# A change to a kernel

A Trainium2 kernel in raw Bass. Each change is traced through the code before it is run; then its result is given, and at the end why.

## The inputs

From the reference program:

~~~python
D_MODEL = 1024
BATCH = 1
SEQ = 1024
DEPTH = 1
HEAD_DIM = D_MODEL // 16
ATTN_HEADS = 6
ATTN_WIDTH = ATTN_HEADS * HEAD_DIM
ATTN_PATTERNS = ((128, 1), (512, 4), (2048, 16))
HEADS_PER_PATTERN = ATTN_HEADS // len(ATTN_PATTERNS)
CONV_GROUPS = 4
CONV_WIDTH = CONV_GROUPS * HEAD_DIM
CONV_TAPS = 31
LRU_HEADS = 6
LRU_WIDTH = LRU_HEADS * HEAD_DIM
LRU_CONV_TAPS = 4
LRU_C = 8.0
MIX_WIDTH = ATTN_WIDTH + CONV_WIDTH + LRU_WIDTH
D_FF = 4 * D_MODEL
RMS_EPS = 1e-6
LN_EPS = 1e-5
Q0 = 0
K0 = Q0 + ATTN_WIDTH
V0 = K0 + ATTN_WIDTH
CA0 = V0 + ATTN_WIDTH
CG0 = CA0 + CONV_WIDTH
LG0 = CG0 + CONV_WIDTH
LX0 = LG0 + LRU_WIDTH
IN_COLS = LX0 + LRU_WIDTH
DEPTH_2 = 2
N_META = 16
POOL_WIDTH = D_MODEL // 2
POOL_WINDOWS = (2, 4, 8, 16)
POOL_GROUPS = len(POOL_WINDOWS)
POOL_GROUP_DIM = POOL_WIDTH // POOL_GROUPS
N_HEADS = 8
QK_NOPE_DIM = 64
QK_ROPE_DIM = 32
QK_HEAD_DIM = QK_NOPE_DIM + QK_ROPE_DIM
V_HEAD_DIM = 64
MLA_WIDTH = N_HEADS * V_HEAD_DIM
KV_LORA_RANK = 256
def setup_inputs(seed=0):
    out = dict(first_inputs(seed))
    for name, value in second_inputs(seed + 1).items():
        if name != "x":
            out[name + "_2"] = value
    return out
def setup_inputs(seed=0):
    import zlib
    import numpy as np
    out = dict(_drawn_inputs(seed))
    spreads = {}
    factors = {'norm1_g': 5.015,
     'conv_dw_b': 4.877,
     'conv_ln_g': 7.251,
     'conv_ln_b': 8.0,
     'lru_ba': 8.0,
     'lru_bx': 8.0,
     'norm2_g': 3.235,
     'final_g': 2.85,
     'meta_tokens_2': 4.621,
     'norm_gain_2': 8.0,
     'pool_scale_2': 8.0,
     'q_a_norm_gain_2': 8.0,
     'kv_a_norm_gain_2': 8.0,
     'w_q_b_2': 2.707,
     'q_norm_gain_2': 8.0,
     'k_norm_gain_2': 8.0}
    for name, (base, spread) in spreads.items():
        noise = np.random.default_rng([zlib.crc32(name.encode()), seed]).standard_normal(out[name].shape)
        drawn = base * np.exp(spread * noise) if base else spread * noise
        out[name] = __import__('jax').numpy.asarray(drawn.astype(out[name].dtype))
    for name, factor in factors.items():
        out[name] = (out[name] * factor).astype(out[name].dtype)
    return out
~~~

## The kernel

This version passes the check below. Parts that the changes do not touch are left out, as marked.

~~~python
from contextlib import ExitStack
import numpy as np
import concourse.bass as bass
from concourse import mybir
F32 = mybir.dt.float32
F32R = mybir.dt.float32r
I32 = mybir.dt.int32
ALU = mybir.AluOpType
ACT = mybir.ActivationFunctionType
AX = mybir.AxisListType.X
P = 128
DM = 1024
KC = DM // P
T1 = 1024
META = 16
T2 = T1 + META
TP = 1044
TB = -(-TP // P)
# ... lines 19 to 24 stand in the diff
ATTN_HEADS, HD = 6, 64
PATTERNS = ((128, 1), (512, 4), (2048, 16))
CONV_TAPS, LRU_TAPS = 31, 4
DFF = 4096
FG = 4
GROUPS = DFF // P // FG
MH, NOPE, ROPE, VD = 8, 64, 32, 64
# ... lines 32 to 34 left out
UW = 1024
PARAM_COLS = {}
def _columns():
    at = 0
# ... lines 39 to 43 left out
        PARAM_COLS[name] = at
        at += n
    return at
NPARAM = _columns()
# ... lines 48 to 76 left out
    def step(self, k=1):
        self.n += k
    def value(self, back=0):
        n = self.n - back
        return n if self.reg is None else self.reg * self.per + n
    def wait(self, eng, back=0):
        if self.reg is None and self.n - back <= 0:
            return
        eng.wait_ge(self.sem, self.value(back))
class Loop:
    def __init__(self, reg, times, counts):
        self.times, self.counts = times, counts
        for c, per in counts:
            c.reg, c.per, c.start = reg, per, c.n
    def end(self):
        for c, per in self.counts:
            assert c.n - c.start == per, (c.sem, c.n - c.start, per)
            c.reg, c.n = None, c.start + per * self.times
UNITS_Z = 19
Z_BEFORE = 10
# ... lines 97 to 100 left out
def build(nc, xT, metaT, pos, params, consts, bands, lru_w, wstream, outT):
    with ExitStack() as ctx:
        def sem(name):
            return ctx.enter_context(nc.semaphore(name))
        start = -(-nc.sbuf_base // 64) * 64
        at = [start]
        def place(name, cols, dt=F32, offset=None):
# ... lines 108 to 113 left out
        X_, _ = place("residual", KC * TP)
# ... lines 115 to 119 left out
        C_, _ = place("shape_consts", NCONST)
        V_, _ = place("params", NPARAM)
        S_, _ = place("small", 64)
# ... lines 123 to 127 left out
        X, Ah, Al = chunks(X_, KC, TP), chunks(Ah_, KC, TP), chunks(Al_, KC, TP)
        Wraw, Wh, Wl = chunks(Wraw_, 2, UW), chunks(Wh_, 2, UW), chunks(Wl_, 2, UW)
        R, F, G = chunks(R_, NR, RW), chunks(F_, 8, RW), chunks(G_, 8, RW)
        ident, ones = C_[:, 0:128], C_[:, 128:256]
        ones96 = C_[:, 256:384]
        def param(name, i=0, rows=slice(0, P)):
            c = PARAM_COLS[name] + i
            return V_[rows, c:c + 1]
        PRING = 6
        QP = 3 * P
# ... lines 138 to 170 left out
        ENDS = [max(n for n in range(NB) if BLOCKS[n][0] == pc) for pc in range(NQP)]
# ... lines 172 to 201 left out
        acc = ctx.enter_context(nc.psum_tensor("acc", [P, 2, 3, 512], F32))
        aux = ctx.enter_context(nc.psum_tensor("aux", [P, 2, 512], F32))
        acc_q, acc_n = acc[:, 0, 0, :], acc[:, 0, 2, :]
        acc_s, acc_r = (acc[:, 1, 0, :], acc[:, 1, 1, :]), (acc[:, 0, 1, :], acc[:, 1, 2, :])
        spill_x = nc.dram_tensor("spill_x", (P, KC * TP), F32, kind="Internal").ap()
        spill_m = nc.dram_tensor("spill_m", (P, KC * TP), F32, kind="Internal").ap()
        spill_t = nc.dram_tensor("spill_t", (P, TP), F32, kind="Internal").ap()
        spill_g = nc.dram_tensor("spill_g", (P, KC * TP), F32, kind="Internal").ap()
        sems = {}
        for name in tuple(f"x_in{j}" for j in range(KC)) + tuple(f"reload{j}" for j in range(KC)) + (
# ... lines 212 to 225 left out
            "rough_ready", "rough_max", "max_ready", "max_turned", "max_row",
# ... lines 227 to 238 stand in the diff
                ("norm", 1, 0, 3), ("norm", 1, 3, 8), ("norm", 2, 0, 8)),
# ... lines 240 to 243 left out
        def acc_view(s, pieces, rows=slice(0, P)):
# ... lines 245 to 281 left out
                    pool.wait_ge(sems["unit_done"], n - 1)
# ... lines 283 to 289 left out
                        pool.wait_ge(sems["unit_done"], i * 2 + (s - 1))
# ... lines 291 to 313 left out
        def _(pe):
# ... lines 315 to 320 left out
            def take(s):
                free[s].wait(pe)
                free[s].step()
            def take_aux(s):
                aux_free[s].wait(pe)
                aux_free[s].step()
# ... lines 327 to 354 left out
            def wide_two(pieces, arrive, ws):
                for s in range(2):
                    unit.step()
                    unit_hi.step()
                    take(s)
                for k in range(KC):
                    pe.wait_ge(arrive[0], arrive[1] + k + 1)
                    for s in range(2):
                        if k == 0:
                            pe.wait_ge(unit.sem, unit.value(1 - s))
                        ins = chunk_products(s, ws[s], 0, k, k, P, Ah, Al, pieces, k == 0, k == KC - 1)
                        if k == KC - 1:
                            ins.then_inc(sems["unit_done"], 1)
# ... lines 368 to 383 left out
                        ins.then_inc(sems["unit_done"], 1)
            def wide_last(ks, ws):
                for s, i in led_pair():
# ... lines 387 to 391 left out
                    if i == KC - 1:
                        ins.then_inc(sems["unit_done"], 1)
                    elif s == 1:
                        ins.then_inc(sems["a_used"], 1)
            def next_unit():
                unit.step()
                unit_hi.step()
                pe.wait_ge(unit_hi.sem, unit_hi.value())
            def await_low():
                pe.wait_ge(unit.sem, unit.value())
# ... lines 402 to 462 stand in the diff
                pe.wait_ge(sems["sum_ready"], c["sum_ready"].value())
                n, w = pieces
                for p in range(n):
                    ins = nc.tensor.matmul(acc[:, s, p, 0:w], ones, squares[:, p * w:p * w + w],
                                           start=True, stop=True)
                ins.then_inc(ready[s], 1)
# ... lines 469 to 471 left out
            wide_two(PIECES1, (sems["a_ready"], a0), (0, 1))
            with pe.Fori(0, Z_BEFORE // 2 - 1) as i:
                loop = Loop(i, Z_BEFORE // 2 - 1, [(unit, 2), (unit_hi, 2), (free[0], 1), (free[1], 1)])
# ... lines 475 to 518 left out
            for g in range(3):
# ... lines 520 to 526 left out
                for j in range(2):
                    for b in range(2):
                        scores(g, j, b)
                    for b in range(2):
# ... lines 531 to 554 left out
                        ins.then_inc(ready[b], 1)
                        c["to_pe"].step()
                        pe.wait_ge(sems["to_pe"], c["to_pe"].value())
                        take_aux(0)
                        nc.tensor.matmul(aux[64 * j:64 * j + 64, 0, :], ones[:, 0:64], DG[:, 0:512],
                                         start=True, stop=True).then_inc(aux_ready[0], 1)
# ... lines 561 to 572 stand in the diff
                        if j == 0 and s == 0:
                            c["f_ready"].step(FG)
# ... lines 575 to 587 stand in the diff
                u = [ws0]
# ... lines 589 to 602 stand in the diff
                    c["f_ready"].step()
                    pe.wait_ge(sems["f_ready"], c["f_ready"].value())
                    matrix(j % 2, w, j * 128, [j], P, G, G[:, 4:8, :], PIECES2, None,
                           None if j < 3 else sems["unit_done"])
# ... lines 607 to 616 left out
                               None if s == 0 else sems["unit_done"])
# ... lines 618 to 639 left out
                            pe.wait_ge(sems["a_ready"], a_count + j + 1)
# ... lines 641 to 654 left out
                            pe.wait_ge(sems["a_ready"], a_count + j + 3)
# ... lines 656 to 819 left out
                for j in range(4):
                    next_unit()
                    w = ws()
                    for s in range(2):
                        if j == 0 and s == 0:
                            c["f_ready"].step(4)
                        matrix(s, w, s * 512, range(4), P, Fy[0], Fy[1], PIECES2,
                               c["f_ready"] if j == 0 and s == 0 else None,
                               None if s == 0 else sems["unit_done"])
                wide_led(PIECES2, (sems["a_ready"], a_count), (ws(), ws()))
                for j in range(2, KC - 2):
                    wide(j % 2, ws(), PIECES2)
                if l == LAYERS - 1:
# ... lines 833 to 839 stand in the diff
        def _(act):
            c = counts()
            free = (c["free0"], c["free1"])
            ready = (c["ready0"], c["ready1"])
            aux_free = (c["aux_free0"], c["aux_free1"])
            aux_ready = (c["aux_ready0"], c["aux_ready1"])
            unit = c["unit_done"]
            def do(ins, name="act_step"):
                ins.then_inc(sems[name], 1)
                c[name].step()
            def after(name="act_step"):
                c[name].wait(act)
            def await_unit(s):
                unit.step()
                act.wait_ge(unit.sem, unit.value())
            def await_ready(s):
                ready[s].step()
                act.wait_ge(ready[s].sem, ready[s].value())
            def release(ins, s):
                do(ins, f"free{s}")
            def copy(out, in_, scale=1.0):
                return nc.scalar.activation(out, in_, ACT.Copy, scale=scale)
# ... lines 862 to 869 left out
            def norm_scale(width, pieces, s, rs, dim, n):
                await_ready(s)
                release(nc.scalar.activation(cut(rs, pieces), acc_view(s, pieces), ACT.Ln,
                                             scale=1.0 / dim, bias=eps_col(1e-6, P)), s)
                after(f"free{s}")
                do(nc.scalar.activation(rs[:, 0:width], rs[:, 0:width], ACT.Exp, scale=-0.5), "rs_ready")
            def norm_stats(src, n, width, pieces, s, slots, rs, dim, eps, arrive):
                for j in range(n):
# ... lines 878 to 893 stand in the diff
                                c["piece_free"].step()
# ... lines 895 to 916 stand in the diff
            for j in range(KC):
                act.dma_start(X[:, j, META:T2], xT[P * j:P * j + P, :]).then_inc(sems[f"x_in{j}"], 16)
# ... lines 919 to 921 left out
            act.wait_ge(sems["to_act"], c["to_act"].value())
# ... lines 923 to 930 left out
            def recurrent_gates(j):
                if j:
                    c["to_act"].step()
                    act.wait_ge(sems["to_act"], c["to_act"].value())
                await_ready(0)
                release(nc.scalar.activation(cut(X[:, 0, :], PIECES1), acc_view(0, PIECES1), ACT.Sigmoid,
                                             bias=param("lbx", j)), 0)
# ... lines 938 to 943 left out
                act.wait_ge(sems["to_act"], c["to_act"].value())
# ... lines 945 to 948 left out
                act.wait_ge(sems["to_act"], c["to_act"].value())
# ... lines 950 to 997 left out
                act.wait_ge(sems["to_act"], c["to_act"].value())
                do(nc.scalar.activation(R[:, 2 + j, 0:T1], X[:, 2 + j, 0:T1], ACT.Sigmoid), "to_dve")
            log_and_exp()
            act.wait_ge(sems["a_ready"], 8 + 3)
# ... lines 1002 to 1015 left out
                        act.wait_ge(sems["to_act"], c["to_act"].value())
# ... lines 1017 to 1047 left out
            act.wait_ge(sems["to_act"], c["to_act"].value())
# ... lines 1049 to 1053 left out
            act.wait_ge(sems["to_act"], c["to_act"].value())
# ... lines 1055 to 1062 left out
            for j in range(KC - 2):
                updated(j % 2)
                square(X[:, j, META:T2], j, [t[:, 0:T1] for t in SQ])
                if j == 4:
                    c["to_act"].step()
                    act.wait_ge(sems["to_act"], c["to_act"].value())
                    do(nc.scalar.activation(R[:, 16, 0:TP], R[:, 16, 0:TP], ACT.Sin))
                    after()
                    rot = slice(ROPE, 2 * ROPE)
                    do(nc.scalar.activation(R[rot, 16, 0:TP], R[rot, 17, 0:TP], ACT.Sin,
                                            scale=param("sign", 0, rot)))
# ... lines 1074 to 1123 stand in the diff
                                            ACT.Sigmoid), "to_dve")
# ... lines 1125 to 1291 left out
                for j in range(4):
                    unit.step()
# ... lines 1294 to 1300 stand in the diff
                if last:
                    for j in range(KC):
                        updated(j % 2)
                        act.dma_start(outT[P * j:P * j + P, :], X[:, j, META:T2]).then_inc(sems["stored"], 16)
                    act.wait_ge(sems["stored"], 16 * KC)
        @block.vector
        def _(dve):
            c = counts()
            free = (c["free0"], c["free1"])
            ready = (c["ready0"], c["ready1"])
            aux_free = (c["aux_free0"], c["aux_free1"])
# ... lines 1312 to 1314 left out
            def do(ins, name="dve_step"):
                ins.then_inc(sems[name], 1)
                c[name].step()
                c[name].wait(dve)
            def await_unit():
                unit.step()
                dve.wait_ge(unit.sem, unit.value())
            def await_ready(s):
                ready[s].step()
                dve.wait_ge(ready[s].sem, ready[s].value())
            def await_free(s):
                free[s].step()
                free[s].wait(dve)
            def from_act():
                c["to_dve"].step()
                dve.wait_ge(sems["to_dve"], c["to_dve"].value())
# ... lines 1331 to 1371 stand in the diff
            def add_square(j, n, slots, cols, last="sum_ready"):
                c["sq_ready"].step()
                if j == 0:
                    return
                dve.wait_ge(sems["sq_ready"], c["sq_ready"].value())
                total = slots[0][:, cols]
                do(vec.tensor_tensor(total, total, slots[1 + j % 2][:, cols], ALU.add),
                   last if j == n - 1 else "sq_free" if j <= n - 3 else "dve_step")
            def normalise(n, src, gain, rs, y, width):
                c["rs_ready"].step()
                dve.wait_ge(sems["rs_ready"], c["rs_ready"].value())
                for j in range(n):
                    do(vec.scalar_tensor_tensor(y[:, 0:width], src(j), param(gain, j), rs[:, 0:width],
                                                ALU.mult, ALU.mult))
# ... lines 1386 to 1391 stand in the diff
            from_act()
            do(vec.tensor_tensor(S_[:, 9:12], S_[:, 9:12], S_[:, 6:9], ALU.add))
            do(vec.tensor_scalar_mul(S_[:, 9:12], S_[:, 9:12], 8.0))
# ... lines 1395 to 1438 left out
                do(vec.tensor_scalar(X[:, 1, full], X[:, 7, full], S_[:, 9 + j:10 + j], None, ALU.mult), "to_act")
# ... lines 1440 to 1476 left out
            dve.wait_ge(sems["rs_ready"], c["rs_ready"].value())
# ... lines 1478 to 1558 left out
            do(vec.tensor_tensor(top, top, R[:, 5, full], ALU.add), "to_act")
# ... lines 1560 to 1564 left out
            def add_to_residual(j, s, pieces, c0, width):
                x = X[:, j, c0:c0 + width].rearrange("p (a b) -> p a b", a=pieces[0])
                do(vec.tensor_tensor(x, acc_view(s, pieces), x, ALU.add), f"free{s}")
# ... lines 1568 to 1588 left out
                do(vec.tensor_scalar(cs, ang, pi, -pi, ALU.min, ALU.max), "to_act")
            dve.wait_ge(sems["xre_in"], 16)
            for j in range(KC - 2):
                await_unit()
# ... lines 1593 to 1599 left out
# ... lines 1600 to 1614 stand in the diff
                    else:
# ... lines 1616 to 1646 stand in the diff
                    u = R[:, g, :]
                    bufs = (X_[:, 4 * TP:4 * TP + 1060], X_[:, 6 * TP:6 * TP + 1060])
                    cur, first = u, 0
# ... lines 1650 to 1694 left out
                dve.wait_ge(sems["t_in"], 16 * (l + 1))
# ... lines 1696 to 1715 left out
                    dve.wait_ge(sems["rs_ready"], c["rs_ready"].value())
# ... lines 1717 to 1735 left out
                do(vec.tensor_copy(S_[:, 40:41], S_[:, 60:61]), "to_act")
# ... lines 1737 to 1848 left out
                do(vec.tensor_copy(S_[:, 40:41], S_[:, 60:61]), "to_act")
                for j in range(2, 4):
                    split(X[:, j, :], Fy[0][:, j, wide], Fy[1][:, j, wide], "f_ready")
                do(vec.tensor_copy(S_[:, 40:41], S_[:, 60:61]), "to_act")
# ... lines 1853 to 1862 left out
                    do(vec.tensor_tensor(y, y, X[:, j, :], ALU.add), "to_act")
# ... lines 1864 to 1882 left out
        at = 0
# ... lines 1884 to 1894 left out
    cols = [cg, cg + P, ca, ca + P] + [lx + P * j for j in range(3)] + [lg + P * j for j in range(3)]
# ... lines 1896 to 1902 left out
    up, down = rows(w["w_up"][0]), rows(w["w_down"][0])
# ... lines 1904 to 2009 left out
~~~

## The check

Each version is built for the chip and then run in the instruction-level simulator with its race detector on. The run must end, and the outputs must be finite and agree with the reference within bounds. A version can fail by a data race, a semaphore race, a deadlock, NaN or inf, wrong values, a read of memory that it has not written, or a refusal by the build. The simulator fills memory that was never written with NaN and refuses most reads of bytes that still belong to an earlier tile.

## Change 1, to the kernel above

~~~diff
--- before.py
+++ after.py
@@ -19,6 +19,13 @@
 LAYERS = 2
 PIECES1 = (2, 512)
 PIECES2 = (3, 348)
+CUTS1 = (META, META + 512, T2)
+CUTS2 = (0, 348, 696, TP)
+CUTS_MID = (META, 348, 696, T2)
+def own_columns(p, cuts):
+    off = META if cuts == CUTS1 else 0
+    return cuts[p] - off, cuts[p + 1] - off
+EPS = 1e-6
 RW = 1060
 NR = 19
 NEG = -1e30
@@ -227,12 +234,16 @@
             "s_ready", "p_in",
             "piece_done", "piece_free", "piece_squared", "piece_total", "piece_summed", "piece_scale",
             "piece_y", "piece_hi", "piece_lo",
+            "gain_squared", "gain_root", "meta_squared", "meta_summed", "meta_scale", "weighed", "plain",
+            "weighed_free", "plain_free", "x1_squared", "x1_total", "x1_summed", "x1_scale", "x1_done",
             "pv_done", "pv_ready0", "pv_ready1", "inv_ready", "inv_used", "av_free0", "av_free1",
         ):
             sems[name] = sem(name)
         block = ctx.enter_context(nc.Block())
         SQ = (R[:, 8, :], R[:, 9, :], R[:, 12, :])
         SQL = ((R[:, 6, :], R[:, 3, :], R[:, 2, :]), (R[:, 7, :], R[:, 1, :], R[:, 0, :]))
+        SPILL_ORDER = (2, 4, 5, 6, 7, 0, 1, 3)
+        SPILLED = (16 * KC, 16 * KC + 16)
         NORM_ORDER = {
             2: (("add", 0), ("norm", 0, 0, 4), ("add", 1), ("norm", 0, 4, 6), ("norm", 0, 6, 8), ("norm", 1, 0, 8)),
             3: (("add", 0), ("norm", 0, 0, 3), ("add", 1), ("norm", 0, 3, 5), ("norm", 0, 5, 8), ("add", 2),
@@ -402,61 +413,106 @@
             def wide(s, ws, pieces, arrive=None, ks=range(KC), m=P):
                 next_unit()
                 matrix(s, ws, 0, ks, m, Ah, Al, pieces, arrive, sems["unit_done"])
-            def sum_piece(p, w):
+            def sum_piece(p, cuts):
+                a, b = own_columns(p, cuts)
                 c["piece_total"].step()
                 pe.wait_ge(sems["piece_total"], c["piece_total"].value())
                 if p >= 2:
                     pe.wait_ge(sems["piece_scale"], c["piece_total"].value() - 2)
-                nc.tensor.matmul(aux[:, p % 2, 0:w], ones, R[:, 8, p * w:p * w + w], start=True,
+                nc.tensor.matmul(aux[:, p % 2, 0:b - a], ones, R[:, 8, a:b], start=True,
                                  stop=True).then_inc(sems["piece_summed"], 1)
-            def piece_products(s, ws, p, w, k, first, end):
-                for t, (wt, x) in enumerate(((Wh, Ah), (Wh, Al), (Wl, Ah))):
+            def piece_products(s, ws, p, w, k, first, end, parts=(0, 1, 2)):
+                pairs = ((Wh, Ah), (Wh, Al), (Wl, Ah))
+                for t in parts:
+                    wt, x = pairs[t]
                     ins = nc.tensor.matmul(acc[:, s, p, 0:w], wt[:, ws, k * P:k * P + P],
                                            x[:, k, p * w:p * w + w], start=(first and t == 0), stop=(end and t == 2))
                 return ins
-            def close_two(ws, pieces):
+            def close_two(ws, pieces, cuts):
                 n, w = pieces
                 for p in range(n):
                     for s in range(2):
                         if p == 0:
                             next_unit()
+                            take(s)
+                            for k in range(KC):
+                                piece_products(s, ws[s], p, w, k, k == 0, False, (0, 1))
                             await_low()
+                            for k in range(KC):
+                                ins = piece_products(s, ws[s], p, w, k, False, k == KC - 1, (2,))
+                            ins.then_inc(sems["piece_done"], 1)
+                        else:
+                            for k in range(KC):
+                                ins = piece_products(s, ws[s], p, w, k, k == 0, k == KC - 1)
+                                if k == KC - 1:
+                                    ins.then_inc(sems["piece_done" if p < n - 1 else "unit_done"], 1)
+                                if s == 0 and k == 4:
+                                    sum_piece(p - 1, cuts)
+            def close_down(ws, cuts):
+                n = len(cuts) - 1
+                next_unit()
+                await_low()
+                pairs = ((Wh, F), (Wh, F[:, 4:8, :]), (Wl, F))
+                for p in range(n):
+                    a, b = cuts[p] - META, cuts[p + 1] - META
+                    for s in range(2):
+                        if p == 0:
                             take(s)
-                        for k in range(KC):
-                            ins = piece_products(s, ws[s], p, w, k, k == 0, k == KC - 1)
-                            if k == KC - 1:
-                                ins.then_inc(sems["piece_done" if p < n - 1 else "unit_done"], 1)
-                            if p and s == 0 and k == 4:
-                                sum_piece(p - 1, w)
-            def open_two(ws, pieces):
+                        for k in range(FG):
+                            for t, (wt, x) in enumerate(pairs):
+                                ins = nc.tensor.matmul(acc[:, s, p, 0:b - a],
+                                                       wt[:, ws, s * 512 + k * P:s * 512 + k * P + P], x[:, k, a:b],
+                                                       start=(k == 0 and t == 0), stop=(k == FG - 1 and t == 2))
+                            if k == FG - 1:
+                                if p < n - 1:
+                                    ins.then_inc(sems["piece_done"], 1)
+                                else:
+                                    ins.then_inc(ready[0] if s == 0 else sems["unit_done"], 1)
+                            if p and s == 1 and k == 1:
+                                sum_piece(p - 1, cuts)
+            def open_two(ws, pieces, cuts):
                 n, w = pieces
                 lo0 = c["piece_lo"].n
                 free0 = c["piece_free"].n
                 c["piece_lo"].step(n * KC)
                 c["piece_free"].step(2 * (n - 1))
-                for p in range(n):
-                    ahead = 4 if p == 0 else 0
-                    at = 0
-                    for j in range(KC + ahead):
-                        for s, k in ((0, j), (1, j - ahead)):
-                            if not 0 <= k < KC:
-                                continue
+                ahead = 4
+                def begin(p, s):
+                    if p < n - 1:
+                        pe.wait_ge(sems["piece_free"], free0 + 2 * p + s + 1)
+                    else:
+                        take(s)
+                def arrived(p, k):
+                    pe.wait_ge(sems["piece_lo"], lo0 + KC * p + k + 1)
+                next_unit()
+                begin(0, 0)
+                for k in range(ahead):
+                    arrived(0, k)
+                    piece_products(0, ws[0], 0, w, k, k == 0, False, (0, 1))
+                await_low()
+                for k in range(ahead):
+                    piece_products(0, ws[0], 0, w, k, False, False, (2,))
+                sum_piece(n - 1, cuts)
+                next_unit()
+                begin(0, 1)
+                for k in range(KC):
+                    if k + ahead < KC:
+                        arrived(0, k + ahead)
+                        piece_products(0, ws[0], 0, w, k + ahead, False, k + ahead == KC - 1)
+                    piece_products(1, ws[1], 0, w, k, k == 0, False, (0, 1))
+                await_low()
+                for k in range(KC):
+                    piece_products(1, ws[1], 0, w, k, False, k == KC - 1, (2,))
+                for p in range(1, n):
+                    for k in range(KC):
+                        for s in range(2):
                             if k == 0:
-                                if p == 0:
-                                    next_unit()
-                                    await_low()
-                                if p < n - 1:
-                                    pe.wait_ge(sems["piece_free"], free0 + 2 * p + s + 1)
-                                else:
-                                    take(s)
+                                begin(p, s)
                             if s == 0:
-                                pe.wait_ge(sems["piece_lo"], lo0 + KC * p + k + 1)
+                                arrived(p, k)
                             ins = piece_products(s, ws[s], p, w, k, k == 0, k == KC - 1)
                             if p == n - 1 and k == KC - 1:
                                 ins.then_inc(sems["unit_done"], 1)
-                            at += 1
-                            if p == 0 and at == 8:
-                                sum_piece(n - 1, w)
             def norm_sum(s, pieces, squares):
                 take(s)
                 c["sum_ready"].step()
@@ -561,12 +617,12 @@
             wide_two(PIECES1, (sems["a_ready"], 8), (1, 0))
             for j in range(2, KC - 2):
                 wide(j % 2, (j + 1) % 2, PIECES1)
-            close_two((1, 0), PIECES1)
-            open_two((1, 0), PIECES1)
-            def expand_group(first):
+            close_two((1, 0), PIECES1, CUTS1)
+            open_two((1, 0), PIECES1, CUTS1)
+            def expand_group(first=False, last=False):
                 for j in range(2 if first else 0, FG):
                     wide(j % 2, (j + 1) % 2, PIECES1)
-                for j in range(4):
+                for j in range(3 if last else 4):
                     next_unit()
                     ws = (j + 1) % 2
                     for s in range(2):
@@ -575,13 +631,22 @@
                         matrix(s, ws, s * 512, range(4), P, F, F[:, 4:8, :], PIECES1,
                                c["f_ready"] if j == 0 and s == 0 else None,
                                None if s == 0 else sems["unit_done"])
-            expand_group(True)
-            with pe.Fori(0, GROUPS - 1) as i:
-                loop = Loop(i, GROUPS - 1, [(unit, FG + 4), (unit_hi, FG + 4), (free[0], FG // 2 + 4),
+            expand_group(first=True)
+            with pe.Fori(0, GROUPS - 2) as i:
+                loop = Loop(i, GROUPS - 2, [(unit, FG + 4), (unit_hi, FG + 4), (free[0], FG // 2 + 4),
                                             (free[1], FG // 2 + 4), (c["f_ready"], FG)])
-                expand_group(False)
+                expand_group()
                 loop.end()
-            norm_sum(0, PIECES1, R[:, 8, :])
+            expand_group(last=True)
+            for t in range(KC):
+                if t == 0:
+                    pe.wait_ge(sems["meta_squared"], 1)
+                    take_aux(1)
+                ins = nc.tensor.matmul(aux[:, 1, 0:META], ones, R[:, 17, META * t:META * t + META],
+                                       start=(t == 0), stop=(t == KC - 1))
+            ins.then_inc(sems["meta_summed"], 1)
+            aux_free[1].wait(pe)
+            close_down(0, CUTS_MID)
             a_count = 16
             ws0 = N_UNITS1 % 2
             for l in range(LAYERS):
@@ -589,14 +654,16 @@
                 def ws():
                     u[0] ^= 1
                     return u[0] ^ 1
-                if l == 0:
-                    norm_sum(0, PIECES2, R[:, 8, :])
-                    wide_two(PIECES2, (sems["a_ready"], a_count), (ws(), ws()))
-                    a_count += 8
-                else:
-                    open_two((ws(), ws()), PIECES2)
+                open_two((ws(), ws()), PIECES2, CUTS_MID if l == 0 else CUTS2)
                 for j in range(2, 8):
                     wide(j % 2, ws(), PIECES2)
+                    if l == 0 and j == 2:
+                        pe.wait_ge(sems["x1_total"], 1)
+                        for p in range(2):
+                            take_aux(p)
+                            ins = nc.tensor.matmul(aux[:, p, :], ones, R[:, 16, CUTS1[p]:CUTS1[p + 1]],
+                                                   start=True, stop=True)
+                        ins.then_inc(sems["x1_summed"], 1)
                 next_unit()
                 w = ws()
                 for j in range(4):
@@ -833,7 +900,7 @@
                     for j in range(KC - 2, KC):
                         wide(j % 2, ws(), PIECES2)
                 else:
-                    close_two((ws(), ws()), PIECES2)
+                    close_two((ws(), ws()), PIECES2, CUTS2)
                 a_count += 8
                 ws0 = u[0]
         @block.scalar
@@ -878,16 +945,20 @@
                     arrive(j)
                     square(src(j), j, [t[:, 0:width] for t in slots])
                 norm_scale(width, pieces, s, rs, dim, n)
-            def norm_pieces(x0, pieces):
-                n, w = pieces
+            def norm_pieces(cuts, root=None):
+                n = len(cuts) - 1
+                if root is None:
+                    unit.step(2)
+                else:
+                    unit.step()
+                    ready[0].step()
                 for s in range(2):
-                    unit.step()
                     free[s].step()
                 sq = (R[:, 9, :], R[:, 12, :])
                 y = (R[:, 11, :], R[:, 18, :])
                 for at, step in enumerate(NORM_ORDER[n]):
                     p = step[1]
-                    cols = slice(p * w, p * w + w)
+                    cols, own = slice(cuts[p], cuts[p + 1]), slice(*own_columns(p, cuts))
                     if step[0] == "add":
                         for s in range(2):
                             if p < n - 1:
@@ -895,22 +966,24 @@
                                 c["piece_free"].wait(act)
                             else:
                                 free[s].wait(act)
-                            do(nc.scalar.activation(sq[s][:, cols], X[:, KC - 2 + s, x0 + p * w:x0 + p * w + w],
-                                                    ACT.Square), "piece_squared")
+                            do(nc.scalar.activation(sq[s][:, own], X[:, KC - 2 + s, cols], ACT.Square,
+                                                    scale=1.0 if root is None else root(KC - 2 + s)),
+                               "piece_squared")
                     else:
                         for j in range(step[2], step[3]):
                             c["piece_y"].step()
                             act.wait_ge(sems["piece_y"], c["piece_y"].value())
-                            do(copy(Ah[:, j, cols], y[j % 2][:, cols]), "piece_hi")
+                            do(copy(Ah[:, j, own], y[j % 2][:, own]), "piece_hi")
                     if at in NORM_SCALE_AFTER[n]:
                         p = NORM_SCALE_AFTER[n].index(at)
-                        cols = slice(p * w, p * w + w)
+                        own = slice(*own_columns(p, cuts))
                         c["piece_summed"].step()
                         act.wait_ge(sems["piece_summed"], c["piece_summed"].value())
-                        do(nc.scalar.activation(R[:, 10, cols], aux[:, p % 2, 0:w], ACT.Ln, scale=1.0 / DM,
-                                                bias=eps_col(1e-6, P)))
+                        do(nc.scalar.activation(R[:, 10, own], aux[:, p % 2, 0:cuts[p + 1] - cuts[p]], ACT.Ln,
+                                                scale=1.0 / DM,
+                                                bias=eps_col(EPS, P) if root is None else S_[:, 59:60]))
                         after()
-                        do(nc.scalar.activation(R[:, 10, cols], R[:, 10, cols], ACT.Exp, scale=-0.5), "piece_scale")
+                        do(nc.scalar.activation(R[:, 10, own], R[:, 10, own], ACT.Exp, scale=-0.5), "piece_scale")
             def eps_col(eps, rows):
                 col = 60 if eps == 1e-6 else 61
                 return S_[0:rows, col:col + 1]
@@ -1074,50 +1147,93 @@
                     after()
                     act.dma_start(spill_t, R[:, 16, 0:TP]).then_inc(sems["t_spilled"], 16)
                     log_and_exp()
-            norm_pieces(META, PIECES1)
+            norm_pieces(CUTS1)
             act.dma_start(X[:, :, 0:META], metaT.rearrange("(c p) t -> p c t", p=P)).then_inc(sems["meta_in"], 16)
-            with act.Fori(0, GROUPS) as i:
-                loop = Loop(i, GROUPS, [(unit, FG + 4), (free[0], FG // 2 + 4), (free[1], FG // 2 + 4),
-                                        (ready[0], 4)])
+            def rectify():
                 for j in range(FG):
                     s = j % 2
                     await_unit(s)
                     release(nc.scalar.activation(cut(R[:, 12 + j, :], PIECES1), acc_view(s, PIECES1),
                                                  ACT.Relu), s)
+            with act.Fori(0, GROUPS - 1) as i:
+                loop = Loop(i, GROUPS - 1, [(unit, FG + 4), (free[0], FG // 2 + 4), (free[1], FG // 2 + 4),
+                                            (ready[0], 4)])
+                rectify()
                 unit.step(4)
                 ready[0].step(4)
                 free[0].step(4)
                 free[1].step(4)
                 loop.end()
-            def both_free():
-                for s in range(2):
-                    free[s].wait(act)
+            act.wait_ge(sems["meta_in"], 16)
+            act.wait_ge(sems["gain_squared"], 1)
             log_and_exp()
-            both_free()
-            norm_stats(lambda j: X[:, j, META:T2], KC, T1, PIECES1, 0, SQ, R[:, 10, :],
-                       DM, 1e-6, lambda j: None)
+            do(nc.scalar.activation(S_[:, 0:8], S_[:, 0:8], ACT.Ln, bias=eps_col(EPS, P)))
+            after()
+            do(nc.scalar.activation(S_[:, 0:8], S_[:, 0:8], ACT.Exp, scale=0.5), "gain_root")
+            do(nc.scalar.activation(R[:, 17, 0:KC * META].rearrange("p (c t) -> p c t", c=KC), X[:, :, 0:META],
+                                    ACT.Square), "meta_squared")
+            rectify()
+            act.wait_ge(sems["meta_summed"], 1)
+            do(nc.scalar.activation(R[:, 17, 128:128 + META], aux[:, 1, 0:META], ACT.Ln, scale=1.0 / DM,
+                                    bias=eps_col(EPS, P)), "aux_free1")
+            c["aux_free1"].wait(act)
+            do(nc.scalar.activation(R[:, 17, 128:128 + META], R[:, 17, 128:128 + META], ACT.Exp, scale=-0.5),
+               "meta_scale")
+            def gain_root(j):
+                return S_[:, j:j + 1]
+            mid = slice(META, T2)
+            act.wait_ge(sems["gain_root"], 1)
+            for j in range(KC - 2):
+                s = j % 2
+                if s:
+                    unit.step()
+                else:
+                    ready[0].step()
+                free[s].step()
+                free[s].wait(act)
+                if j > 2:
+                    act.wait_ge(sems["weighed_free"], j - 2)
+                do(nc.scalar.activation((R[:, 8, mid], R[:, 9, mid], R[:, 12, mid])[0 if j == 0 else 1 + j % 2],
+                                        X[:, j, mid], ACT.Square, scale=gain_root(j)), "weighed")
+                if j > 2:
+                    act.wait_ge(sems["plain_free"], j - 2)
+                do(nc.scalar.activation((R[:, 16, mid], R[:, 13, mid], R[:, 14, mid])[0 if j == 0 else 1 + j % 2],
+                                        X[:, j, mid], ACT.Square), "plain")
             def by_signal(j):
                 c["to_act"].step()
                 act.wait_ge(sems["to_act"], c["to_act"].value())
             for l in range(LAYERS):
                 last = l == LAYERS - 1
                 if l == 0:
-                    act.wait_ge(sems["meta_in"], 16)
-                    norm_stats(lambda j: X[:, j, :], KC, TP, PIECES2, 0, SQ, R[:, 10, :],
-                               DM, 1e-6, by_signal)
+                    norm_pieces(CUTS_MID, gain_root)
+                    for s in range(2):
+                        do(nc.scalar.activation(R[:, 13 + s, mid], X[:, KC - 2 + s, mid], ACT.Square), "x1_squared")
                 else:
                     for j in range(KC - 2):
                         updated(j % 2)
                         square(X[:, j, :], j, [t[:, 0:TP] for t in SQ])
-                    norm_pieces(0, PIECES2)
-                act.dma_start(spill_x, X_[:]).then_inc(sems["spilled"], 16)
+                    norm_pieces(CUTS2)
+                    act.dma_start(spill_x, X_[:]).then_inc(sems["spilled"], 16)
                 act.wait_ge(sems["t_spilled"], 16)
-                act.dma_start(R[:, 17, 0:TP], spill_t).then_inc(sems["t_in"], 16)
+                def residual_scale():
+                    act.wait_ge(sems["x1_summed"], 1)
+                    for p in range(2):
+                        do(nc.scalar.activation(R[:, 13, CUTS1[p]:CUTS1[p + 1]], aux[:, p, :], ACT.Ln,
+                                                scale=1.0 / DM, bias=eps_col(EPS, P)), f"aux_free{p}")
+                    c["aux_free1"].wait(act)
+                    do(nc.scalar.activation(R[:, 13, mid], R[:, 13, mid], ACT.Exp, scale=-0.5), "x1_scale")
                 for j in range(4):
                     await_unit(j % 2)
                     if j == 0:
                         by_signal(0)
                     release(copy(cut(R[:, j, 16:], PIECES2), acc_view(j % 2, PIECES2)), j % 2)
+                    if l == 0 and j == 1:
+                        residual_scale()
+                if l == 0:
+                    for i, j in enumerate(SPILL_ORDER):
+                        act.wait_ge(sems["x1_done"], i + 1)
+                        act.dma_start(spill_x[:, TP * j:TP * j + TP], X[:, j, :]).then_inc(sems["spilled"], 16)
+                act.dma_start(R[:, 17, 0:TP], spill_t).then_inc(sems["t_in"], 16)
                 for j in range(4):
                     await_unit(j % 2)
                     do(nc.scalar.activation(cut(R[:, 4 + j, :], PIECES2), acc_view(j % 2, PIECES2),
@@ -1294,7 +1410,7 @@
                     ready[0].step()
                     free[0].step()
                     free[1].step()
-                act.wait_ge(sems["spilled"], 16 * (l + 1))
+                act.wait_ge(sems["spilled"], SPILLED[l])
                 for j in range(KC):
                     by_signal(0)
                     reload(X[:, j, :], spill_x, j)
@@ -1331,41 +1447,42 @@
             def split(src, hi, lo, name):
                 do(vec.tensor_copy(hi, src))
                 do(vec.tensor_tensor(lo, src, hi.bitcast(F32), ALU.subtract), name)
-            def norm_pieces(x0, pieces, gain):
-                n, w = pieces
+            def norm_pieces(cuts, gain, down=False):
+                n = len(cuts) - 1
                 sq, total = (R[:, 9, :], R[:, 12, :]), R[:, 8, :]
                 y = (R[:, 11, :], R[:, 18, :])
-                scaled = [0]
                 for step in NORM_ORDER[n]:
                     p = step[1]
-                    cols = slice(p * w, p * w + w)
+                    cols, own = slice(cuts[p], cuts[p + 1]), slice(*own_columns(p, cuts))
                     if step[0] == "add":
                         for s in range(2):
-                            x = X[:, KC - 2 + s, x0 + p * w:x0 + p * w + w]
+                            x = X[:, KC - 2 + s, cols]
                             if p < n - 1:
                                 c["piece_done"].step()
                                 dve.wait_ge(sems["piece_done"], c["piece_done"].value())
+                            elif down and s == 0:
+                                await_ready(0)
                             else:
                                 await_unit()
-                            do(vec.tensor_tensor(x, acc[:, s, p, 0:w], x, ALU.add),
+                            do(vec.tensor_tensor(x, acc[:, s, p, 0:cuts[p + 1] - cuts[p]], x, ALU.add),
                                "piece_free" if p < n - 1 else f"free{s}")
                         for s in range(2):
                             c["piece_squared"].step()
                             dve.wait_ge(sems["piece_squared"], c["piece_squared"].value())
-                            do(vec.tensor_tensor(total[:, cols], total[:, cols], sq[s][:, cols], ALU.add),
+                            do(vec.tensor_tensor(total[:, own], total[:, own], sq[s][:, own], ALU.add),
                                "piece_total" if s else "dve_step")
                         continue
                     def low(j):
                         c["piece_hi"].step()
                         dve.wait_ge(sems["piece_hi"], c["piece_hi"].value())
-                        do(vec.tensor_tensor(Al[:, j, cols], y[j % 2][:, cols], Ah[:, j, cols].bitcast(F32),
+                        do(vec.tensor_tensor(Al[:, j, own], y[j % 2][:, own], Ah[:, j, own].bitcast(F32),
                                              ALU.subtract), "piece_lo")
                     if step[2] == 0:
                         c["piece_scale"].step()
                         dve.wait_ge(sems["piece_scale"], c["piece_scale"].value())
                     for j in range(step[2], step[3]):
-                        do(vec.scalar_tensor_tensor(y[j % 2][:, cols], X[:, j, x0 + p * w:x0 + p * w + w],
-                                                    param(gain, j), R[:, 10, cols], ALU.mult, ALU.mult), "piece_y")
+                        do(vec.scalar_tensor_tensor(y[j % 2][:, own], X[:, j, cols], gain(j), R[:, 10, own],
+                                                    ALU.mult, ALU.mult), "piece_y")
                         if j > step[2]:
                             low(j - 1)
                     low(step[3] - 1)
@@ -1386,6 +1503,7 @@
                     split(y[:, 0:width], Ah[:, j, 0:width], Al[:, j, 0:width], "a_ready")
             dve.wait_ge(sems["consts_in"], 32)
             do(vec.memset(S_[:, 0:62], 1e-6))
+            do(vec.memset(S_[:, 59:60], EPS * EPS))
             do(vec.memset(S_[:, 61:62], 1e-5), "to_act")
             do(vec.tensor_scalar(S_[:, 9:12], V_[:, PARAM_COLS["lam"]:PARAM_COLS["lam"] + 3], -1.0, 0.0,
                                  ALU.mult, ALU.max))
@@ -1600,15 +1718,18 @@
                 if j == 3:
                     sine_arguments()
             add_square(KC - 3, KC - 2, SQ, full, "dve_step")
-            norm_pieces(META, PIECES1, "norm2")
-            with dve.Fori(0, GROUPS) as i:
-                loop = Loop(i, GROUPS, [(unit, FG + 4), (free[0], FG // 2 + 4), (free[1], FG // 2 + 4),
-                                        (ready[0], 4), (c["f_ready"], FG), (c["dve_step"], 2 * FG)])
+            norm_pieces(CUTS1, lambda j: param("norm2", j))
+            do(vec.memset(X[:, :, T2:TP], 0.0))
+            def square_group():
                 for j in range(FG):
                     unit.step()
                     await_free(j % 2)
                     do(vec.tensor_tensor(R[:, 11, full], R[:, 12 + j, full], R[:, 12 + j, full], ALU.mult))
                     split(R[:, 11, full], F[:, j, full], F[:, 4 + j, full], "f_ready")
+            with dve.Fori(0, GROUPS - 1) as i:
+                loop = Loop(i, GROUPS - 1, [(unit, FG + 4), (free[0], FG // 2 + 4), (free[1], FG // 2 + 4),
+                                            (ready[0], 4), (c["f_ready"], FG), (c["dve_step"], 2 * FG)])
+                square_group()
                 for j in range(KC):
                     if j % 2:
                         await_unit()
@@ -1616,31 +1737,55 @@
                         await_ready(0)
                     add_to_residual(j, j % 2, PIECES1, META, T1)
                 loop.end()
-            ready[0].step()
-            free[0].step()
-            do(vec.memset(X[:, :, T2:TP], 0.0))
+            final, first = PARAM_COLS["final"], PARAM_COLS["n2_0"]
+            do(vec.tensor_tensor(S_[:, 8:16], V_[:, final:final + 8], V_[:, first:first + 8], ALU.mult))
+            do(vec.tensor_tensor(S_[:, 0:8], V_[:, final:final + 8], V_[:, final:final + 8], ALU.mult),
+               "gain_squared")
+            square_group()
+            dve.wait_ge(sems["meta_in"], 16)
+            dve.wait_ge(sems["meta_scale"], 1)
+            meta = R[:, 17, 256:256 + KC * META].rearrange("p (c t) -> p c t", c=KC)
+            do(vec.tensor_tensor(meta, X[:, :, 0:META], R[:, 17, 128:128 + META].unsqueeze(1).to_broadcast([P, KC, META]),
+                                 ALU.mult))
             for j in range(KC):
-                add_square(j, KC, SQ, full)
-            c["rs_ready"].step()
-            dve.wait_ge(sems["rs_ready"], c["rs_ready"].value())
-            for j in range(KC):
-                do(vec.scalar_tensor_tensor(X[:, j, META:T2], X[:, j, META:T2], param("final", j),
-                                            R[:, 10, full], ALU.mult, ALU.mult), "to_act")
-                if j:
-                    add_square(j - 1, KC, SQ, slice(0, TP))
-            add_square(KC - 1, KC, SQ, slice(0, TP))
+                do(vec.tensor_scalar(meta[:, j, :], meta[:, j, :], param("n2_0", j), None, ALU.mult))
+            do(vec.tensor_copy(Ah[:, :, 0:META], meta))
+            do(vec.tensor_tensor(Al[:, :, 0:META], meta, Ah[:, :, 0:META].bitcast(F32), ALU.subtract))
+            for t in (Ah, Al):
+                do(vec.tensor_copy(t[:, :, T2:TP], X[:, :, T2:TP]))
+            mid = slice(META, T2)
+            totals = ((R[:, 8, mid], R[:, 9, mid], R[:, 12, mid], "weighed"),
+                      (R[:, 16, mid], R[:, 13, mid], R[:, 14, mid], "plain"))
+            for j in range(KC - 2):
+                if j % 2:
+                    await_unit()
+                else:
+                    await_ready(0)
+                add_to_residual(j, j % 2, PIECES1, META, T1)
+                if j > 1:
+                    for slots in totals:
+                        dve.wait_ge(sems[slots[3]], j)
+                        do(vec.tensor_tensor(slots[0], slots[0], slots[1 + (j - 1) % 2], ALU.add), slots[3] + "_free")
+            for slots in totals:
+                dve.wait_ge(sems[slots[3]], KC - 2)
+                do(vec.tensor_tensor(slots[0], slots[0], slots[1 + (KC - 3) % 2], ALU.add), slots[3] + "_free")
             wide = slice(0, TP)
-            dve.wait_ge(sems["meta_in"], 16)
             for l in range(LAYERS):
                 last = l == LAYERS - 1
                 if l == 0:
-                    ready[0].step()
-                    free[0].step()
-                    normalise(KC, lambda j: X[:, j, :], f"n2_{l}", R[:, 10, :], R[:, 11, :], TP)
+                    norm_pieces(CUTS_MID, lambda j: S_[:, 8 + j:9 + j], down=True)
+                    for s in range(2):
+                        dve.wait_ge(sems["x1_squared"], s + 1)
+                        do(vec.tensor_tensor(R[:, 16, mid], R[:, 16, mid], R[:, 13 + s, mid], ALU.add),
+                           "x1_total" if s else "dve_step")
+                    dve.wait_ge(sems["x1_scale"], 1)
+                    for j in SPILL_ORDER:
+                        do(vec.scalar_tensor_tensor(X[:, j, mid], X[:, j, mid], param("final", j), R[:, 13, mid],
+                                                    ALU.mult, ALU.mult), "x1_done")
                 else:
-                    norm_pieces(0, PIECES2, f"n2_{l}")
+                    norm_pieces(CUTS2, lambda j: param(f"n2_{l}", j))
                 do(vec.memset(R[:, 0:4, 0:16], 0.0), "to_act")
-                dve.wait_ge(sems["spilled"], 16 * (l + 1))
+                dve.wait_ge(sems["spilled"], SPILLED[l])
                 for g in range(4):
                     unit.step()
                     await_free(g % 2)
~~~

### Trace

1. Hunks in diff order.
- Constants: `CUTS1 = (16, 528, 1040)`, `CUTS2 = (0, 348, 696, 1044)`, `CUTS_MID = (16, 348, 696, 1040)`, `own_columns`, `EPS`.
- Semaphores: fourteen new names, from `gain_squared` to `x1_done`. `SPILL_ORDER`, `SPILLED = (128, 144)`.
- PE helpers: `sum_piece`, `piece_products` with `parts`, `close_two`, new `close_down`, rewritten `open_two`. They touch the acc and aux banks, F, Wh, Wl, Ah, Al.
- PE program: `expand_group(first, last)`, a loop of `GROUPS - 2`, a meta sum into `aux[:, 1, 0:16]`, `close_down`, and the x1 sum inside layer 0.
- ACT: `norm_pieces(cuts, root)`, a loop of `GROUPS - 1`, gain root, meta squares in R 17, a last `rectify()`, `weighed` squares in R 8/9/12, `plain` squares in R 16/13/14, `residual_scale`, spill by chunk.
- DVE: `norm_pieces` with `down`, the `EPS * EPS` column 59, `square_group`, a loop of `GROUPS - 1`, gains in `S_[:, 0:16]`, meta columns of Ah/Al, running totals, x1 scaling.

2. `close_two`, n=2. At p=0 each s takes acc, runs t=0,1 for k=0..7 with start only at k=0, t=0, then `await_low()`, then t=2 with stop at k=7. One bank per (s, p), one start each. `piece_done` rises by 2 and `unit_done` by 2, as the removed code gave. Closed.

3. `open_two`, n=3. s=0 covers k=0..3, then k+4 = 4..7 during the s=1 pass, with stop at `k + ahead == KC - 1`. Does Wl of slot 0 get read before arrival? `await_low()` precedes the `(2,)` pass. s=1 reads chunk k at trip k, while s=0 has waited for chunk k+4 at trips 0..3, so all eight have arrived by k=3. Closed.

4. Algebra of the fused norm. With r the first scale, y = x·g·g2 / sqrt(mean(g²x²) + EPS·mean(x²) + EPS²). ACT forms `S_[:, 0:8]` as exp(0.5·ln(g² + EPS)) and squares x with that scale. The bias is column 59, EPS². This equals the two norms in sequence. Closed.

5. Group count. `GROUPS` is 4096/128/4 = 8. PE: one first group, 6 in the loop, one last. ACT and DVE: 7 in the loop and one after. ACT per trip: free0 gets 2 releases plus `step(4)` = 6 = `FG // 2 + 4`, unit 4+4 = 8. PE last group: 3 downs plus the `close_down` take give 4 takes per s. The totals agree.

6. Squares ring. ACT j=1 writes index 2 (R 12), j=2 index 1 (R 9), j=3 R 12 after `weighed_free` >= 1. DVE at j=2 waits `weighed` >= 2 and adds index `1 + 1 % 2` = 2, R 12, then increments the free. j=4 waits 2, j=5 waits 3. After the loop DVE adds index 2 for chunk 5. Consistent.

7. Order around the last group. How does each engine proceed after seven full groups?
DVE: `gain_squared`, then `square_group()`, then
`dve.wait_ge(sems["meta_in"], 16)`
`dve.wait_ge(sems["meta_scale"], 1)`
and only afterwards `add_to_residual(j, j % 2, PIECES1, META, T1)` for j=0..5.
ACT: waits `meta_in`, `gain_squared`, makes `gain_root` and `meta_squared`, runs `rectify()`, then
`act.wait_ge(sems["meta_summed"], 1)`, followed by the Ln and the Exp that increments `meta_scale`.
PE: `expand_group(last=True)`, then the loop over t, which waits `meta_squared`, ends with `ins.then_inc(sems["meta_summed"], 1)`, then `close_down`.
The up half goes through: PE's `wide` is released by ACT's `rectify()`, which needs from DVE only `gain_squared`, and DVE gives that before `square_group()`. `meta_squared` also depends on nothing later. No cycle so far.

8. Can PE reach the meta sum? `expand_group(last=True)` contains down units j=0, 1, 2, each running `matrix(0, ...)` and `matrix(1, ...)`. Does `matrix` take the accumulator? Its body is left out, but the loop constant decides it: per trip PE must step free0 by `FG // 2 + 4` = 6. `wide` holds only `next_unit()` and `matrix`, so four `wide` calls give 2 steps on free0 and four downs give 4. The only `matrix` calls are those, so each `matrix` steps free[s] once. `take(s)` is `free[s].wait(pe)` followed by `free[s].step()`, so it waits for every earlier take on s to be released.

9. Values, with B the free0 count after the last group's two up units on s=0.
- Down j=0, s=0: waits free0 >= B, met by ACT's `rectify()`. Count becomes B+1. The product ends with an increment of ready0.
- Down j=0, s=1: the same on free1, with `unit_done`.
- Down j=1, s=0: waits free0 >= B+1. Who makes that increment? ACT's releases are all spent. Its next statement is the wait on `meta_summed`. Its later `free[s].step(); free[s].wait(act)` lines increment nothing. The increment is DVE's `f"free{s}"` inside `add_to_residual(0, 0, ...)`.
- DVE reaches that line only after `meta_scale` >= 1.

10. Could `meta_scale` come from elsewhere? Its one increment is ACT's Exp, after `meta_summed` >= 1. `meta_summed` has one increment, the PE matmul after `expand_group(last=True)`. PE runs its stream in program order and stands at down j=1. The cycle is: PE waits free0 (DVE), DVE waits `meta_scale` (ACT), ACT waits `meta_summed` (PE). It involves no timing, so every schedule meets it. In the removed code DVE went from squares straight to the adds in each group, and waited `meta_in` only later, so this cycle is new.

11. Does the wait in question protect the same accumulator? Yes: s=0 of `acc` with pieces 0 and 1 is written by each down with s=0, so the wait is real rather than a spare count.

12. Remaining places. ACT's plain square j=0 writes `R[:, 16, mid]`, while the DMA `spill_t` read `R[:, 16, 0:TP]` and its `t_spilled` wait stands later in ACT's stream. A later DMA on the same queue, `meta_in`, is waited for. The Trainium skill (DMA: Bandwidth & Descriptors) says a later descriptor's completion on one queue of one engine implies that the earlier one finished reading. Both cover 128 partitions and so use 16 engines. Whether the detector credits that is unsettled. This write lies beyond the `meta_summed` wait, so it is never reached.

13. `close_down` itself: widths 332, 348, 344 fit one bank each, `piece_done` +4, ready0 +1, `unit_done` +1, matching DVE's `down=True` path. `aux_free[1].wait(pe)` guards aux bank 1 before `sum_piece(1)`. Nothing wrong there, but it also lies past the stop.

14. Weighing: the possible race on R 16 depends on the detector and comes later. The three-engine cycle is certain and comes first, at the second down unit of the last feed-forward group. The forecast is that the run stops there with PE, DVE and ACT waiting on one another.

Verdict before the run: it deadlocks (chance of passing: 3 in 100).

### Result

The version deadlocked.

~~~text
DeadlockException: Deadlock detected!
simulate(): machine quiescent with 56 timeline(s) still parked — deadlock:
  core 0 I-128: parked on SemWait { wait: SyncWait { sync_type: semaphore, id: 125, ant_name: Some("unit_done"), wait_mode: sem_ge_reg, wait_value: None, wait_reg: Some("Pool_tmp_125") }, receive_overhead_ns: 35 }
  core 0 I-16981: parked on SemWait { wait: SyncWait { sync_type: semaphore, id: 195, ant_name: Some("meta_summed"), wait_mode: sem_ge_imm, wait_value: Some(1), wait_reg: None }, receive_overhead_ns: 8 }
  core 0 I-20492: parked on SemWait { wait: SyncWait { sync_type: semaphore, id: 196, ant_name: Some("meta_scale"), wait_mode: sem_ge_imm, wait_value: Some(1), wait_reg: None }, receive_overhead_ns: 7 }
[cut]
~~~

## Trying a fix

Steps 9 and 10 name this cycle; the parked waits on `meta_summed` and `meta_scale` are ACT's and DVE's. The sum must precede the last group's downs. The same slip follows: ACT's `by_signal(0)` needs the `R[:, 0:4, 0:16]` memset, which DVE places behind `x1_scale`, made later by ACT's `residual_scale()`.

~~~diff
--- before.py
+++ after.py
@@ -638,5 +638,4 @@
                 expand_group()
                 loop.end()
-            expand_group(last=True)
             for t in range(KC):
                 if t == 0:
@@ -646,4 +645,5 @@
                                        start=(t == 0), stop=(t == KC - 1))
             ins.then_inc(sems["meta_summed"], 1)
+            expand_group(last=True)
             aux_free[1].wait(pe)
             close_down(0, CUTS_MID)
@@ -1779,4 +1779,5 @@
                         do(vec.tensor_tensor(R[:, 16, mid], R[:, 16, mid], R[:, 13 + s, mid], ALU.add),
                            "x1_total" if s else "dve_step")
+                    do(vec.memset(R[:, 0:4, 0:16], 0.0), "to_act")
                     dve.wait_ge(sems["x1_scale"], 1)
                     for j in SPILL_ORDER:
@@ -1785,5 +1786,5 @@
                 else:
                     norm_pieces(CUTS2, lambda j: param(f"n2_{l}", j))
-                do(vec.memset(R[:, 0:4, 0:16], 0.0), "to_act")
+                    do(vec.memset(R[:, 0:4, 0:16], 0.0), "to_act")
                 dve.wait_ge(sems["spilled"], SPILLED[l])
                 for g in range(4):
~~~

`meta_squared` needs only seven finished groups, so PE can sum before the last one; the `aux_free[1]` wait stays behind that group because ACT reads aux after `rectify()`. The earlier memset lets ACT release the first copies, so PE reaches the x1 sum. No count changes. Remaining risks are the `spill_t` read of R 16 against the plain square, which step 12 left open, and the left-out uses of `aux_free1`. Chance of passing: 66 in 100.

The patched version passed the check.

The run confirms that both moves together end the deadlock; neither was tested alone, and the patched version was not run on a chip. The patch cures the fault. It also adds an order: the last group's up units now stand behind PE's wait on `meta_squared`. "The sum must precede the last group's downs" is too strict: down j=0 could precede it, since down j=1 is the first that needs DVE's add.

## Why change 1 failed

The rule comes from the code: each engine runs its stream in order, so a wait never passes when its increment can come only after that same wait. Before the change DVE went from the squares straight to the adds in each group, and no signal from a PE sum stood between them.

The second fault follows the same rule. An engine may not hold back a signal until after a wait whose producer first needs that signal, as DVE did in layer 0 with the `to_act` of the memset. Before the change DVE signalled `to_act` once for each scaled chunk and, up to that memset, waited for nothing that ACT made only after a copy.

A chip would hang too: the waits are real semaphores, and the Trainium skill (Debugging Trainium Hangs) names unsatisfiable waits as a cause.

The trace in hindsight. The forecast was right. Steps 7 to 10 decided it. Step 8 inferred the take inside the left-out `matrix` body from the loop constant 6 = 2 + 4, and the runs agree with that, though PE's parked wait is not among the printed ones. Steps 12 and 13, on the remaining places, passed over the second cycle, between `x1_scale` and `to_act` in layer 0, which the printed lines show; no run met it alone. Step 12's doubt over `R[:, 16, mid]` against the `spill_t` DMA was not reached in the failing run. The patched version keeps those lines, and its pass shows only that this check accepts them, not that a chip is safe.

To carry over. When a change puts a side computation across engines inside a pipeline of accumulator hand-offs, follow each new wait to its producer and check that the producer's engine does not first need, directly or through another engine, a signal that the waiting engine gives later. After the first cycle is found, check the other new waits in the same way.
